# Transformer block: attention, convolution, product-key experts and a gated per-layer embedding

A Trainium2 kernel in Tile, and a series of changes to it. Each change is traced through the code, then its result is given.

The kernel takes 512 tokens in four blocks of 128 through RMS norm, attention beside a gated convolution, a product-key expert layer and a closing gated embedding. Most large products run as three float32r matmuls in `mm3` on high and low halves that `Stream.split`, `split_u` or `split_v` prepares from DMA-loaded weights. Blocks 0 and 1 gather expert rows through `bg`, a background queue stepped between other work, while blocks 2 and 3 run densely over 128 chunks of 128 experts, with hidden chunks kept in `ring` or in DRAM as `gad`. Apart from `gp`, PSUM is handed out by `bank`, which rotates through the one-slot tags of a group, each group with its own counter. Tile derives the semaphores and gives each tile its slot at its first write, once the readers of the slot's former tile are done.

## The inputs

The reference program's inputs, by name, type and shape:

~~~text
x: float32 [1, 512, 2048]
p: float32 [1, 1, 512, 256]
g_mix: float32 [1, 2048]
w_in: float32 [1, 2048, 8704]
g_q: float32 [1, 128]
g_k: float32 [1, 128]
conv_w: float32 [1, 3, 1024]
w_attn_out: float32 [1, 1024, 2048]
w_conv_out: float32 [1, 1024, 2048]
w_out: float32 [1, 2048, 2048]
g_ffn: float32 [1, 2048]
w_peer_q: float32 [1, 2048, 2048]
peer_sub_keys: float32 [1, 8, 2, 128, 128]
peer_u: float32 [1, 16384, 2048]
peer_v: float32 [1, 16384, 2048]
g_ple: float32 [1, 2048]
w_ple: float32 [1, 256, 2048]
w_ple_gate: float32 [1, 2048, 2048]
~~~

## The kernel

This version passes the check below. Parts that the changes do not touch are left out, as marked.

~~~python
from contextlib import ExitStack
import numpy as np
import concourse.bass as bass
import concourse.tile as tile
from concourse import mybir
from concourse._compat import with_exitstack
F32 = mybir.dt.float32
F32R = mybir.dt.float32r
BF16 = mybir.dt.bfloat16
I32 = mybir.dt.int32
U32 = mybir.dt.uint32
AF = mybir.ActivationFunctionType
ALU = mybir.AluOpType
AX = mybir.AxisListType
P = 128
D = 2048
S = 512
NB = S // P
KC = D // P
HD = 128
NQ, NKV = 8, 2
ATTN_W = 1024
KV_W = 256
CONV_W = 1024
OFF_CH = ATTN_W + 2 * KV_W
OFF_CB = OFF_CH + CONV_W
OFF_CC = OFF_CB + CONV_W
OFF_GA = OFF_CC + CONV_W
OFF_GC = OFF_GA + D
W_IN = OFF_GC + D
PH = 8
TOPK = 16
PLE = 256
EPS = 1e-6
GRID_W = 64
NE = 16384
KKY = 2
WSG = 1
BGQ = 2.2
WSR = 8
BGA = 1.0
BGE = 0
LA = 24
BGV = 1.5
WSP = 8
WS0 = 4
BGF = 1.6
EV0 = 2
BG0 = 1.2
BGU = 1.33
BGP = 2.3
WSL = 0
BG1 = 2.2
BG2 = 1.5
BGD = 1.7
STEP = 2.45
VB = 7
WSH = 8
LAGC = 8
AHEAD = 3
NACT = 1
NROWS = 4
@with_exitstack
def block_kernel(ctx: ExitStack, tc: tile.TileContext, a, out):
    nc = tc.nc
    ctx.enter_context(tc.manual_schedule())
    def pool(name, bufs=1, **kw):
        return tc.tile_pool(name=name, bufs=bufs, **kw)
    cp = ctx.enter_context(pool("const"))
    wp = ctx.enter_context(pool("wts", side="right"))
    dp = ctx.enter_context(pool("dram", space=bass.MemoryType.DRAM))
    pp = ctx.enter_context(pool("psum", space=bass.MemoryType.PSUM))
    LOW, HIGH = ("b0", "b1", "b2", "b3"), ("b4", "b5", "b6", "b7")
    highs = ExitStack()
    high = [highs.enter_context(pool("psum_high", space=bass.MemoryType.PSUM))]
    every = [LOW + HIGH]
    banks_used = {}
    def bank(name, group=None):
        group = group or every[0]
        i = banks_used[group] = banks_used.get(group, -1) + 1
        tag = group[i % len(group)]
        return (pp if tag in LOW else high[0]).tile([P, 512], F32, name=name, tag=tag, bufs=1)
    class Stream:
        def __init__(self):
            self.items, self.loaded, self.parts, self.halves = [], 0, [], []
            self.used, self.share, self.turn = 0, 0, 0
        def restart(self, share):
            self.__init__()
            self.done, self.share = 0, share
        def add(self, w, k0, kn, n0, nn, raw=False, tile_of=None):
            self.items.append((w, k0, kn, n0, nn, raw, tile_of))
        def load(self, n=4):
            while self.loaded < len(self.items):
                w, k0, kn, n0, nn, raw, tile_of = self.items[self.loaded]
                if self.loaded >= self.used + getattr(tile_of, "depth", n):
                    break
                t = tile_of() if tile_of else wp.tile([P, kn * nn], F32, name="wraw", tag="wraw", bufs=4)
                src = w(k0, kn, n0, nn)
                if len(src.shape) == 4:
                    nc.sync.dma_start(t.rearrange("p (g k n) -> p g k n", g=src.shape[1], n=nn), src)
                else:
                    nc.sync.dma_start(t.rearrange("p (k n) -> p k n", k=kn), src)
                t = t.rearrange("p (k n) -> p k n", k=kn)
                kp = kn if raw else 512 // nn
                first = len(self.parts)
                for k in range(0, kn, kp):
                    self.parts.append((t[:, k:k + kp, :], raw))
                self.halves.append((first, kp, kn))
                self.loaded += 1
        def split(self, upto):
            for i in range(getattr(self, "done", 0), min(upto + 1, len(self.parts))):
                t, raw = self.parts[i]
                if not raw:
                    sh = [P, t.shape[1], t.shape[2]]
                    h = wp.tile(sh, F32R, name="wh", tag="wh", bufs=4)
                    l = wp.tile(sh, F32R, name="wl", tag="wl", bufs=4)
                    nc.scalar.activation(h, t, AF.Copy)
                    self.turn = self.turn % 8 + self.share
                    (nc.gpsimd if self.turn >= 8 else nc.vector).tensor_sub(l, t, h.bitcast(F32))
                    self.parts[i] = ((h, l), raw)
                self.done = i + 1
        def next(self):
            self.load()
            first, kp, kn = self.halves[self.used]
            self.used += 1
            self.load()
            stream = self
            class Piece:
                def __getitem__(self, j):
                    i = first + j // kp
                    stream.split(i + AHEAD)
                    t, raw = stream.parts[i]
                    if raw:
                        return t[:, j % kp, :]
                    return t[0][:, j % kp, :], t[1][:, j % kp, :]
            return Piece()
    class Ring:
        depth = 4 + 2 * NROWS - 1
        def __init__(self):
            self.i = 0
        def __call__(self):
            i = self.i % (4 + 2 * NROWS)
            self.i += 1
            if i < 4:
                return wp.tile([P, 1024], F32, name="wraw", tag="wraw", bufs=4)
            if i % 2 == 0:
                self.t = rows("wring")
            return self.t[:, i % 2 * 1024:(i % 2 + 1) * 1024]
    def laid(name, kn0, nn0, off=0):
        w = a[name]
        def piece(k0, kn, n0, nn):
            j, n = k0 // kn0, kn // kn0
            assert nn == nn0 and (n0 - off) % nn == 0 and n * kn0 == kn and j * kn0 == k0
            i = (n0 - off) // nn
            if n == 1:
                return w[i, j].rearrange("p (k n) -> p k n", n=nn)
            return w[i, j:j + n].rearrange("g p (k n) -> p g k n", n=nn)
        return piece
# ... lines 159 to 165 left out
    w_pg, w_pl = laid("w_ple_gate", 2, 512), laid("w_ple", 2, 512)
    def cols_f(w, kt, n0, raw=False, tile_of=None):
        for k0 in range(0, kt, 4):
            ws.add(w, k0, 4, n0, 256, raw, tile_of)
    def cols_t(w, kt, n0):
        for k0 in range(0, kt, 2):
            ws.add(w, k0, 2, n0, 512)
    for first in (True, False):
# ... lines 174 to 187 left out
        for h in range(PH):
            cols_f(w_pq, KC, 256 * h, first)
    def mm3(ps, ah, al, bh, bl, first, last):
        nc.tensor.matmul(ps, ah, bh, start=first, stop=False)
        nc.tensor.matmul(ps, ah, bl, start=False, stop=False)
        nc.tensor.matmul(ps, al, bh, start=False, stop=last)
    ident = cp.tile([P, P], F32, name="ident")
    nc.gpsimd.memset(ident, 0.0)
    nc.gpsimd.affine_select(out=ident, in_=ident, compare_op=ALU.not_equal, fill=1.0, base=0,
                            pattern=[[-1, P]], channel_multiplier=1)
    def bcast(src, n):
        return bass.AP(tensor=src.tensor, offset=src.offset, ap=[[0, P], [1, n]])
    def rstd_of(ss, n, scale, dst, tmp_pool, nm):
        v = tmp_pool.tile([P, n], F32, name=nm + "v", tag="nt_v")
        r = tmp_pool.tile([P, n], F32, name=nm + "r", tag="nt_r")
        q = tmp_pool.tile([P, n], F32, name=nm + "q", tag="nt_q")
        nc.vector.tensor_scalar(v, ss, scale, EPS, op0=ALU.mult, op1=ALU.add)
        nc.scalar.activation(r, v, AF.Sqrt)
        nc.vector.reciprocal(r, r)
        nc.vector.tensor_mul(q, r, r)
        nc.vector.tensor_mul(q, q, v)
        nc.vector.tensor_scalar(q, q, -0.5, 1.5, op0=ALU.mult, op1=ALU.add)
        nc.vector.tensor_mul(dst, r, q)
    sm = ctx.enter_context(pool("small"))
    def transposed(src, hT, lT, b, nm):
        get = src if callable(src) else lambda q4: src[:, q4 * 512:(q4 + 1) * 512]
        ahead = [get(0), get(1)]
        late = []
        for q4 in range(4):
            s_ = ahead.pop(0)
            ps = bank(nm, LOW + HIGH[:2])
            for j in range(4):
                nc.tensor.transpose(ps[:, j * P:(j + 1) * P], s_[:, j * P:(j + 1) * P], ident)
            if q4 + 2 < 4:
                ahead.append(get(q4 + 2))
            pv = ps.rearrange("p (j t) -> p j t", t=P)
            hs = hT[:, q4 * 4:q4 * 4 + 4, b * P:(b + 1) * P]
            nc.scalar.activation(hs, pv, AF.Copy)
            late.append((lT[:, q4 * 4:q4 * 4 + 4, b * P:(b + 1) * P], pv, hs))
            if q4:
                l, p0_, h0_ = late.pop(0)
                nc.vector.tensor_sub(l, p0_, h0_.bitcast(F32))
        l, p0_, h0_ = late.pop(0)
        nc.vector.tensor_sub(l, p0_, h0_.bitcast(F32))
    def turner(srcs, gain, tile_of, group=None, keep=None):
        scaled = {}
        def scale(q4):
            if q4 < 4:
                cs_ = slice(q4 * 512, (q4 + 1) * 512)
                for i, (x, r, dst, b) in enumerate(srcs):
                    t = scaled[q4, i] = tile_of()
                    nc.vector.scalar_tensor_tensor(t, x[:, cs_], r, gain[:, cs_], op0=ALU.mult, op1=ALU.mult)
                    if keep is not None and i == 0:
                        nc.scalar.activation(keep[:, cs_], t, AF.Copy)
        def turn(q4):
            if q4 < 4:
                pss = []
                def evict():
                    (x, r, dst, b), ps = pss.pop(0)
                    pv = ps.rearrange("p (j t) -> p j t", t=P)
                    d = [y[:, q4 * 4:q4 * 4 + 4, b * P:(b + 1) * P] for y in dst]
                    nc.scalar.activation(d[0], pv, AF.Copy)
                    if len(d) > 1:
                        nc.vector.tensor_sub(d[1], pv, d[0].bitcast(F32))
                banks = group(q4) if callable(group) else group
                for i, src in enumerate(srcs):
                    if banks and len(pss) == len(banks):
                        evict()
                    t = scaled.pop((q4, i))
                    ps = bank("tq", banks)
                    for j in range(4):
                        nc.tensor.transpose(ps[:, j * P:(j + 1) * P], t[:, j * P:(j + 1) * P], ident)
                    pss.append((src, ps))
                scale(q4 + 2)
                while pss:
                    evict()
        scale(0)
        scale(1)
        turn(0)
        return turn
    xv = a["x"][0].rearrange("(b p) d -> b p d", p=P)
    TB = 2 * P
    TR = S - P
    u_t, v_t = a["peer_u"][0], a["peer_v"][0]
    gd = dp.tile([16, P, P, 16], F32, name="gd")
    gad = dp.tile([LA - LAGC, P, TB], F32, name="gad")
    x1d = dp.tile([2, P, D], F32, name="x1d")
    x2d = dp.tile([P, D], F32, name="x2d")
    idxA, gateA, dots, rsA, gp, x2A = {}, {}, {}, {}, [], {}
    def block_tiles(p_, b):
        idxA[b] = p_.tile([P, P], I32, name=f"idx{b}")
        gateA[b] = p_.tile([P, P], F32, name=f"gateA{b}")
        dots[b] = p_.tile([P, P], F32, name=f"dots{b}")
    def rows(nm="rows"):
        return rp.tile([P, D], F32, name=nm, tag="rows", bufs=NROWS)
    tbufs = [4]
    def tmp(shape, dt=F32, nm="t1"):
        return lt.tile([P] + shape, dt, name=nm, tag="t1", bufs=tbufs[0])
    def tA_pair():
        return [lta.tile([P, KC, P], F32R, name="tA" + s, tag="tA" + s) for s in "HL"]
    ssq = sm.tile([P, 4, 4], F32, name="ssq3")
    def square(x, acc):
        junk = sm.tile([P, 512], BF16, name="junk")
        nc.scalar.activation(junk, x, AF.Square, accum_out=acc)
    class Bg:
        def __init__(self):
            self.gens, self.ahead, self.out, self.credit = [], [], 0, 0.0
        def add(self, g):
            self.gens.append(g)
        def fill(self):
            while self.gens:
                s = getattr(self, "held", None) or next(self.gens[0], None)
                self.held = None
                if s is None:
                    self.gens.pop(0)
                elif self.out + s[0] > NROWS:
                    self.held = s
                    return
                else:
                    s[2]()
                    self.ahead.append(s)
                    self.out += s[0]
        def settle(self):
            while self.ahead:
                self.step(False)
        def step(self, fill=True):
            if fill:
                self.fill()
            if not self.ahead:
                return False
            s = self.ahead.pop(0)
            s[3]()
            self.out -= s[0]
            self.credit -= s[1]
            return True
        def __call__(self, us):
            self.credit = min(self.credit + us, 30.0)
            while self.credit > 0 and self.step():
                pass
        def drain(self):
            while self.step():
                pass
    bg = Bg()
    def gather(dst, src, ix):
        nc.gpsimd.indirect_dma_start(out=dst, out_offset=None, in_=src,
                                     in_offset=bass.IndirectOffsetOnAxis(ap=ix, axis=0))
# ... lines 334 to 336 left out
            def issue_h2():
                g.extend([rows("gffn1"), rows("x1")])
                nc.gpsimd.dma_start(g[0], bcast(a["g_ffn"], D))
                nc.gpsimd.dma_start(g[1], x1d[1])
            def consume_h2():
                for q in range(4):
                    cs_ = slice(q * 512, (q + 1) * 512)
                    nc.vector.scalar_tensor_tensor(gp[0][:, cs_], g[1][:, cs_], rsA[b], g[0][:, cs_],
                                                   op0=ALU.mult, op1=ALU.mult)
# ... lines 346 to 348 left out
            def issue(k=k, t=t):
                t.append(rows())
                gather(t[0], u_t, idxA[b][:, k:k + 1])
            def consume(k=k, t=t):
                nc.vector.scalar_tensor_tensor(t[0], t[0], 1.0, gp[0], op0=ALU.mult, op1=ALU.mult,
                                               accum_out=dots[b][:, k:k + 1])
            yield 1, STEP, issue, consume
    def v_steps(b):
        def start():
            nc.scalar.activation(dots[b], dots[b], AF.Gelu)
            nc.vector.tensor_mul(dots[b], dots[b], gateA[b])
        for k in range(P):
            t = []
            def issue(k=k, t=t):
                t.append(rows())
                gather(t[0], v_t, idxA[b][:, k:k + 1])
            def consume(k=k, t=t):
                if k == 0:
                    start()
                    nc.vector.tensor_scalar_mul(gp[0], t[0], dots[b][:, :1])
                else:
                    nc.vector.scalar_tensor_tensor(gp[0], t[0], dots[b][:, k:k + 1], gp[0],
                                                   op0=ALU.mult, op1=ALU.add)
            yield 1, STEP, issue, consume
        x = []
        def issue_x():
            x.append(rows("x2"))
            nc.gpsimd.dma_start(x[0], x1d[b])
# ... lines 377 to 386 left out
    def w_out(srcs, xts, us):
        nb = len(xts)
        ssn = sm.tile([P, nb, 4], F32, name="ssn", tag="ssn")
# ... lines 390 to 404 left out
        ssr = sm.tile([P, nb], F32, name="ssr", tag="ssr")
        rs1 = sm.tile([P, nb], F32, name="rs1", tag="rs1")
# ... lines 407 to 409 left out
    def load_gffn(t):
        nc.sync.dma_start(t, bcast(a["g_ffn"], D))
        return t
    io16 = cp.tile([P, TOPK], BF16, name="io16")
    nc.gpsimd.iota(io16, pattern=[[1, TOPK]], base=0, channel_multiplier=0,
                   allow_small_or_imprecise_dtypes=True)
    io128 = cp.tile([P, P], F32, name="io128")
    nc.gpsimd.iota(io128, pattern=[[1, P]], base=0, channel_multiplier=0,
                   allow_small_or_imprecise_dtypes=True)
    def load_keys(kt):
        nc.sync.dma_start(kt, a["peer_keys_cols"])
        return kt.rearrange("p (q t) -> p q t", t=P)
# ... lines 422 to 432 left out
    class Sel:
        def __init__(self, nb):
            self.nb = nb
            self.tv = lt.tile([P, nb, PH, TOPK], F32, name="tv", tag="tv")
            self.ij = [lt.tile([P, nb, P], F32, name=f"ij{s}", tag=f"ij{s}") for s in range(2)]
            self.gate = lt.tile([P, nb, P], F32, name="gate", tag="gate")
        def head(self, h, hp):
            nb, tv = self.nb, self.tv
            def t_(shape, dt, n, bufs=1):
                return lt.tile([P, nb] + shape, dt, name=n, tag=n, bufs=bufs)
# ... lines 443 to 452 left out
            z2 = lt.tile([P, nb, 100], F32, name="z2", tag="z")
# ... lines 454 to 485 left out
        def finish(self):
# ... lines 487 to 492 left out
            gs = lt.tile([P, nb * PH], F32, name="gs", tag="gs")
# ... lines 494 to 496 left out
    def scores(h, psA, psB, sel, blk):
        qA = tmp([256], nm="qa")
        nc.scalar.activation(qA, psA[:, :256], AF.Copy)
        hp = lt.tile([P, sel.nb, 2, P], F32, name="hp", tag="hp", bufs=2)
        if psB:
            qB = lt.tile([P, 2, TB], F32, name="qb", tag="h2B", bufs=6)
# ... lines 503 to 530 left out
        bg.add(u_steps(blk, h))
    def peer_q(tA, tB, sel, blk, us, before=None):
        run = []
        def advance():
            for g in list(run):
                if next(g, 0) == 0:
                    run.remove(g)
# ... lines 538 to 559 left out
        def rest():
            while run:
                advance()
                yield 3.0
        return rest()
    def finish_A(b, sel):
        sel.finish()
        nc.vector.tensor_copy(gateA[b], sel.gate[:, 0, :])
        bg.add(v_steps(b))
# ... lines 569 to 573 left out
    hR = [actp.tile([P, KC, TR], F32R, name="hR" + s) for s in "HL"]
# ... lines 575 to 578 left out
    HW_ = P + 2
    x1_0 = fp.tile([P, D], F32, name="x1_0")
    h0 = [fp.tile([P, KC, P], F32R, name="h0" + s) for s in "HL"]
    conv0 = [fp.tile([P, 8, P], F32R, name="conv0" + s) for s in "HL"]
    attn0 = [fp.tile([P, 8, P], F32R, name="attn0" + s) for s in "HL"]
    kT = ap_.tile([P, NKV, S], F32, name="kT")
    vsb = ap_.tile([P, NB, KV_W], F32, name="vsb")
    cosT = ap_.tile([P, NB, HD], F32, name="cosT")
    sinT = ap_.tile([P, NB, HD], F32, name="sinT")
    gqk = ap_.tile([P, 2, HD], F32, name="gqk")
    cwT = ap_.tile([P, 24], F32, name="cwT")
    halo = ap_.tile([P, 8], F32, name="halo")
    def h_of(b):
        return (h0, 0) if b == 0 else (hR, (b - 1) * P)
    def tokens_by_512(blocks, us=0, also=None, group=None):
        pss = [bank("qkv", group) for _ in blocks]
        for kt in range(8):
            w = ws.next()
            for j in range(2):
                k = kt * 2 + j
                for ps, b in zip(pss, blocks):
                    (xh, xl), t0 = h_of(b)
                    mm3(ps, xh[:, k, t0:t0 + P], xl[:, k, t0:t0 + P], w[j][0], w[j][1], k == 0, k == KC - 1)
            if also:
                also()
            bg(us)
        return pss
    with pool("p0", side="right") as p0:
        gmix = p0.tile([P, D], F32, name="gmix")
        xs = [x1_0] + [rows("x0") for _ in range(NB - 1)]
        for b in range(NB):
            if b:
                nc.sync.dma_start(xs[b], xv[b])
            else:
# ... lines 613 to 615 left out
                warm = sm.tile([P, 1], F32, name="warm", tag="rs0", bufs=4)
# ... lines 617 to 626 left out
        crow = p0.tile([24, P], F32, name="crow")
        nc.sync.dma_start(crow, a["conv_w"][0].rearrange("k (c p) -> (k c) p", p=P))
        def rms_x(b):
            sq = p0.tile([P, D], BF16, name="sq0")
            ss = sm.tile([P, 2], F32, name="ss0", bufs=2)
            rs = sm.tile([P, 1], F32, name="rs0", bufs=4)
            n = 2 if b == 0 else 1
            for x in range(n):
                cs_ = slice(x * (D // n), (x + 1) * (D // n))
                nc.scalar.activation(sq[:, cs_], xs[b][:, cs_], AF.Square, accum_out=ss[:, x:x + 1])
            if n == 2:
                nc.vector.tensor_add(ss[:, :1], ss[:, :1], ss[:, 1:])
            rstd_of(ss[:, :1], 1, 1.0 / D, rs, sm, "n0")
            return rs
        def scale_x(b, rs, eng):
            hb = rows("hb") if b == 0 else xs[b]
            if b == 0:
                for q in range(4):
                    cs_ = slice(q * 512, (q + 1) * 512)
                    eng.scalar_tensor_tensor(hb[:, cs_], xs[b][:, cs_], rs, gmix[:, cs_], op0=ALU.mult, op1=ALU.mult)
            elif eng is nc.gpsimd:
                eng.tensor_scalar_mul(hb, xs[b], rs)
                eng.tensor_mul(hb, hb, gmix)
            else:
                eng.scalar_tensor_tensor(hb, xs[b], rs, gmix, op0=ALU.mult, op1=ALU.mult)
            return hb
        def turn_x(b, hb):
            (hH, hL), t0 = h_of(b)
            transposed(hb, hH, hL, t0 // P, "tp0")
# ... lines 656 to 658 left out
        r2 = rms_x(2)
        hb2 = scale_x(2, r2, nc.gpsimd)
        turn_x(1, hb1)
        ws.split(2)
        hb3 = scale_x(3, rms_x(3), nc.gpsimd)
        qps = tokens_by_512([0], group=HIGH[2:])
        turn_x(2, hb2)
        qps += tokens_by_512([0], group=HIGH[2:])
        turn_x(3, hb3)
        ps = bank("cw", LOW)
        nc.tensor.transpose(ps[:, :24], crow, ident[:24, :24])
        nc.vector.tensor_copy(cwT, ps[:, :24])
    h0fs = ExitStack()
    h0f = h0fs.enter_context(pool("h0f", side="right")).tile([P, KC, HW_], F32, name="h0f")
    for c in range(0, KC, 4):
        cs_ = slice(c, c + 4)
        nc.gpsimd.tensor_add(h0f[:, cs_, :P], h0[0][:, cs_, :].bitcast(F32), h0[1][:, cs_, :].bitcast(F32))
    nc.gpsimd.tensor_add(h0f[:, :, P:], hR[0][:, :, :HW_ - P].bitcast(F32), hR[1][:, :, :HW_ - P].bitcast(F32))
    def norm_rope(qp, x, nb, nh, b0, gi):
        n = nb * nh
        ss = sm.tile([P, n], F32, name="ssq", tag="ssq")
        rs = sm.tile([P, n], F32, name="rsq", tag="rsq")
        xf = x.rearrange("p b h d -> p (b h d)")
        x3 = x.rearrange("p b h d -> p (b h) d")
        r = qp.tile([P, nb, nh, HD], F32, name="rot", tag="t1")
        nc.scalar.activation(r.rearrange("p b h d -> p (b h d)"), xf, AF.Square)
        nc.vector.reduce_sum(ss, r.rearrange("p b h d -> p (b h) d"), axis=AX.X)
        rstd_of(ss, n, 1.0 / HD, rs, sm, "nq")
        nc.vector.tensor_mul(x3, x3, rs[:, :, None].to_broadcast([P, n, HD]))
        nc.vector.tensor_mul(x3, x3, gqk[:, None, gi, :].to_broadcast([P, n, HD]))
        yield
# ... lines 690 to 700 left out
        yield
    def turned(parts, dst):
        ps = bank("qkt", att_banks[0])
        n = len(parts)
        for j, t in enumerate(parts):
            nc.tensor.transpose(ps[:, j * P:(j + 1) * P], t, ident)
        nc.scalar.activation(dst, ps[:, :n * P].rearrange("p (j t) -> p j t", t=P), AF.Copy)
    sc = HD ** -0.5
    att_banks, conv_banks = [None], [None]
    def att_steps(qT, nq):
        with pool("soft", side="right") as sp:
            PT, prev, avq = {}, [], []
            def finish(h, b, pr):
# ... lines 714 to 716 left out
                if b == 0:
                    PT[h] = sp.tile([P, 4, nq * P], F32, name="PT", bufs=2)
# ... lines 719 to 722 left out
            def av(h):
                ps = bank("av", att_banks[0])[:, :nq * P]
                kv = h // 4
                for j in range(4):
                    nc.tensor.matmul(ps, vsb[:, j, kv * HD:(kv + 1) * HD], PT[h][:, j, :],
                                     start=(j == 0), stop=(j == 3))
                nc.scalar.activation(qT[:, h, :], ps, AF.Copy)
            for h in range(NQ):
                for b in range(nq):
# ... lines 732 to 735 left out
                    mx = sm.tile([P, 1], F32, name="mx", bufs=2)
                    sum_ = sm.tile([P, 1], F32, name="sum", bufs=2)
                    pr = sp.tile([P, S], F32, name="pr", bufs=3)
# ... lines 739 to 751 left out
            yield
    def conv_bank(tiles, x, nt, nm, us):
        ps = bank(nm, conv_banks[0])[:, :nt]
        for k0 in (0, 8):
# ... lines 756 to 765 left out
    def conv_steps(x, nt, out_, us):
        no = out_[0].shape[2]
        with pool("cv") as cv:
            for c in range(8):
                got = []
                yield from conv_bank(got, x, nt, "ch", us)
                u = cv.tile([P, nt], F32, name="chs", bufs=2)
# ... lines 773 to 775 left out
                o = cv.tile([P, no], F32, name="cvo", bufs=2)
# ... lines 777 to 790 left out
                nc.vector.tensor_sub(out_[1][:, c, :], o, out_[0][:, c, :].bitcast(F32))
    def side_by_side(main, other, every, us):
        live = True
        for i, _ in enumerate(main):
            if live and i % every == 0:
                live = next(other, 0) is None
                bg(us)
        while live:
            live = next(other, 0) is None
    def att0():
        with pool("qk0", side="right") as qp:
            qk = qp.tile([P, 1, NQ, HD], F32, name="qk")
            kk = qp.tile([P, NB, NKV, HD], F32, name="kk")
# ... lines 804 to 821 left out
    qT0 = fp.tile([P, NQ, P], F32, name="qT0")
# ... lines 823 to 825 left out
    h0fs.close()
    def attn_parts(qT, dst):
        for c in range(0, NQ, 2):
            nc.scalar.activation(dst[0][:, c:c + 2, :], qT[:, c:c + 2, :], AF.Copy)
            nc.vector.tensor_sub(dst[1][:, c:c + 2, :], qT[:, c:c + 2, :], dst[0][:, c:c + 2, :].bitcast(F32))
# ... lines 831 to 873 left out
    gp.append(gps.enter_context(pool("psum_rows", space=bass.MemoryType.PSUM)).tile([P, D], F32, name="gp"))
    tA = [lt.tile([P, KC, P], F32, name="tA", tag="tAH")]
    turn = turner([(x1_0, rs[:, 0:1], tA, 0)], gffn, lambda: lt.tile([P, 512], F32, name="h2T", bufs=3),
# ... lines 877 to 891 left out
    convR = [mp.tile([P, 8, TR], F32R, name="convR" + s) for s in "HL"]
    qts = ExitStack()
    qT = qts.enter_context(pool("qT", side="right")).tile([P, NQ, TR], F32, name="qT")
    def att_rest():
        with pool("qk", side="right") as qp:
            qk = qp.tile([P, NB - 1, NQ, HD], F32, name="qk")
# ... lines 898 to 915 left out
    attnR = [mb.tile([P, NQ, TR], F32R, name="attnR" + s) for s in "HL"]
# ... lines 917 to 921 left out
    mrg = mrs.enter_context(pool("mrg", side="right")).tile([P, KC, TR], F32, name="mrg")
    with pool("mix2") as m2:
        for p_ in range(8):
            sg = {}
            for nm, xh, xl, kt in (("ga", hH, hL, KC), ("gc", hH, hL, KC), ("ya", attnH, attnL, 8),
# ... lines 927 to 937 left out
                for n in range(2):
# ... lines 939 to 942 left out
                    elif nm == "gc":
                        sg["gc", n] = m2.tile([P, TR], F32, name="sgc", bufs=2)
# ... lines 945 to 955 left out
    accB = [ac.tile([P, D], F32, name=f"accB{b}") for b in range(2)]
    block_tiles(ac, 1)
    ring = ac.tile([P, 9, TB], F32, name="ring")
    mns = ExitStack()
    mn = mns.enter_context(pool("main"))
    picks = mn.tile([P, 4, TB], F32, name="picks")
    pickT = [picks[:, i, :] for i in range(4)]
    def tB_pair():
        return [mn.tile([P, KC, TB], F32R, name="tB" + s, tag="tB" + s) for s in "HL"]
    lts = ExitStack()
    lta = lts.enter_context(pool("tA"))
    x1_1 = lta.tile([P, D], F32, name="x1_1")
# ... lines 968 to 981 left out
    keysT = load_keys(lt.tile([P, D], F32, name="keysT", tag="k8"))
# ... lines 983 to 986 left out
    turn = turner([(accB[0], rs[:, 1:2], tB, 0), (accB[1], rs[:, 2:3], tB, 1), (x1_1, rs[:, 0:1], tA, 0)], gffn,
                  lambda: lt.tile([P, 512], F32, name="h2B", tag="h2B", bufs=6))
# ... lines 989 to 994 left out
    def prepare():
        nonlocal dn
        yield from sel_rest
        finish_A(1, sel)
        yield 3.0
        for b in range(2):
            ps = bank("pkt", ("b2",))
            for i, t in enumerate((sel.ij[0], sel.ij[1], sel.gate)):
                nc.tensor.transpose(ps[:, i * P:(i + 1) * P], t[:, 1 + b, :], ident)
            for i in range(3):
                nc.scalar.activation(pickT[i][:, b * P:(b + 1) * P], ps[:, i * P:(i + 1) * P], AF.Copy)
        nc.scalar.mul(pickT[3], pickT[0], -1.0)
        lts.close()
        dn = dns.enter_context(pool("dense"))
        yield 1.0
        def one_hots(t0):
            oj = dn.tile([P, 4, P], F32, name="oj", tag="vraw", bufs=4)
            oi = dn.tile([P, 4, P], F32, name="oi", tag="vh" if t0 % 8 else "vl", bufs=VB)
            for i in range(NACT):
                nc.scalar.activation(oi[:, i, :], io128, AF.Abs, bias=pickT[3][:, t0 + i:t0 + i + 1])
            for i in range(NACT):
                nc.scalar.activation(oi[:, i, :], oi[:, i, :], AF.Relu, bias=pickT[2][:, t0 + i:t0 + i + 1],
                                     scale=-4.0)
            nc.vector.tensor_tensor(oj, pickT[1][:, t0:t0 + 4, None].to_broadcast([P, 4, P]),
                                    io128[:, None, :].to_broadcast([P, 4, P]), op=ALU.is_equal)
            for i in range(NACT, 4):
                t = slice(t0 + i, t0 + i + 1)
                (nc.gpsimd if i == NACT else nc.vector).tensor_scalar(
                    oi[:, i, :], io128, pickT[0][:, t], pickT[2][:, t], op0=ALU.is_equal, op1=ALU.mult)
            return oj, oi
        nxt = [one_hots(4 * i) for i in range(3)]
        for tg in range(16):
            st = dn.tile([P, P, 16], F32, name="Gst", tag="G", bufs=2)
            for q in range(4):
                t0 = tg * 16 + q * 4
                oj, oi = nxt.pop(0)
                if t0 + 12 < TB:
                    nxt.append(one_hots(t0 + 12))
                ps = bank("Gp", ("b2", "b3"))
                for i in range(4):
                    nc.tensor.matmul(ps[:, i * P:(i + 1) * P], oj[:, i, :], oi[:, i, :], start=True, stop=True)
                nc.scalar.activation(st[:, :, q * 4:q * 4 + 4].rearrange("p i t -> p t i"),
                                     ps.rearrange("p (t i) -> p t i", t=4), AF.Copy)
                yield 1.3
            nc.scalar.dma_start(gd[tg], st)
    dn = None
    NCH = NE // P
    LAG = LAGC
    uq, ga, hidp, gt = {}, {}, {}, {}
    uraw, vraw, vspl = {}, {}, {}
    def load_u(c):
        for s in range(2):
            t = wp.tile([P, D // 2], F32, name="uraw", tag="wraw", bufs=4)
            nc.sync.dma_start(t, a["peer_u_cols"][c, :, s * 1024:(s + 1) * 1024])
            uraw[c, s] = t.rearrange("p (k e) -> p k e", e=P)
    def load_v(p_, q):
        t = dn.tile([P, 2, 512], F32, name="vraw", tag="vraw", bufs=4)
        nc.sync.dma_start(t, a["peer_v_tiles"][p_, q].rearrange("p (c d) -> p c d", c=2))
        vraw[p_, q] = t
    def split_v(p_, q, parts):
        t = vraw[p_, q]
        for i in parts:
            h = dn.tile([P, 512], F32R, name="vh", tag="vh", bufs=VB)
            l = dn.tile([P, 512], F32R, name="vl", tag="vl", bufs=VB)
            nc.scalar.activation(h, t[:, i, :], AF.Copy)
            (nc.vector if only[0] and i else nc.gpsimd).tensor_sub(l, t[:, i, :], h.bitcast(F32))
            vspl[p_, q, i] = (h, l)
    def load_G(g8):
        t = dn.tile([P, 16, 8, 16], F32, name="G", tag="G", bufs=2)
        nc.sync.dma_start(t.rearrange("p g i t -> p g (i t)"),
                          gd[:, :, g8 * 8:(g8 + 1) * 8, :].rearrange("g j i t -> j g (i t)"))
        gt[g8] = t
    def split_u(c, q):
        t = uraw[c, q // 2][:, q % 2 * 4:q % 2 * 4 + 4, :]
        h = wp.tile([P, 4, P], F32R, name="uh", tag="wh", bufs=4)
        l = wp.tile([P, 4, P], F32R, name="ul", tag="wl", bufs=4)
        nc.scalar.activation(h, t, AF.Copy)
        (nc.gpsimd if q == 3 or (c < LA and q == 1) else nc.vector).tensor_sub(l, t, h.bitcast(F32))
        uq[c, q] = (h, l)
    def A(c, q, ps):
        h, l = uq.pop((c, q))
        for j in range(4):
            k = q * 4 + j
            mm3(ps, h[:, j, :], l[:, j, :], tB[0][:, k, :], tB[1][:, k, :], k == 0, k == KC - 1)
    def hid_of(c):
        i = c % 2
        if i == 0:
            hidp[c // 2] = [dn.tile([P, 2, TB], F32R, name="hid" + s, tag="hid" + s, bufs=4) for s in "HL"]
# ... lines 1083 to 1093 left out
    def load_ga(c):
        nc.sync.dma_start(picks[:, c % 4, :], gad[c])
# ... lines 1096 to 1110 left out
    def add_up():
        while sums:
            square(*sums.pop(0))
        while full:
            q, tb, v, last = full.pop()
            o = accB[tb][:, q * 512:(q + 1) * 512]
            nc.vector.tensor_add(o, v, o)
            if last:
                sums.append((o, ssq[:, tb, q:q + 1]))
    vq = [(2 * r + s, q) for r in range(NCH // 4) for q in range(4) for s in range(2)]
    vi = [0, 0]
    def v_load(n):
        for _ in range(n):
            if vi[0] < len(vq):
                load_v(*vq[vi[0]])
                vi[0] += 1
    def v_split(parts=(0, 1)):
        if vi[1] < len(vq):
            split_v(*vq[vi[1]], parts)
            if 1 in parts:
                del vraw[vq[vi[1]]]
                vi[1] += 1
    def last_tables():
        nonlocal gple, x2_0, praw, pT
        th = mn.tile([P, 2, D], F32, name="last", tag="tBH")
        tl = mn.tile([P, 2, 2, S], F32R, name="pT", tag="tBL")
        gple, x2_0 = th[:, 0], th[:, 1]
        pT = [tl[:, 0], tl[:, 1]]
        praw = picks.rearrange("p (j c) t -> p j (c t)", j=2)
        nc.sync.dma_start(praw, a["p_cols"].rearrange("p (j t) -> p j t", t=S))
        nc.sync.dma_start(gple, bcast(a["g_ple"], D))
        nc.sync.dma_start(x2_0, x2d)
        spare.extend(picks[:, 2 * i:2 * i + 2].rearrange("p c t -> p (c t)") for i in range(2))
        spare.extend(ring[:, 2 * i:2 * i + 2].rearrange("p c t -> p (c t)") for i in range(4))
        ws.restart(WSP)
        for first in (True, False):
            for n in range(4):
                cols_t(w_pl, 2, n * 512)
            for n in range(4):
                cols_t(w_pg, KC, n * 512)
    gple = x2_0 = praw = pT = None
    spare = []
    prep = prepare()
    only = [False]
    SP = LA - LAG
    def v_step(n):
        d = n // 2
        if n % 2 == 0:
            g = (d + 10) // 8
            if d % 8 == 6 and 1 < g < NCH // 8:
                load_G(g)
            for i in {0: (), 1: (d + 3,), 2: (d + 3,), 3: (d + 3, d + 4)}[d % 4]:
                if i < NCH:
                    hid_of(i)
        v_load(1)
        v_split((0, 1) if n % 2 == 0 else (0,))
        V(n // 8, n // 2 % 4, n % 2)
        if n % 2:
            v_split((1,))
    load_u(0)
    for q in range(4):
        split_u(0, q)
        next(prep, None)
    pa, dve = None, 0.0
    for c in range(NCH + LAG):
# ... lines 1176 to 1179 left out
        if c == LA - 5:
            for _ in prep:
                pass
            for i in range(4):
                load_ga(i)
        if c == LA - 4:
            load_G(0)
        if c == LA - 3:
            load_G(1)
        if LA - 4 < c < LA:
            v_load(1)
        if c == LA - 1:
            only[0] = True
            v_split()
            v_load(1)
            v_split()
        if c == LA:
            for i in range(4):
                hid_of(i)
            for n in range(2 * SP):
                v_step(n)
                bg(BGV)
        only[0] = c >= NCH or c == LA - 1
        if c == NCH:
            last_tables()
        if c == NCH + 2:
            ws.load()
            for j in range(2):
                nc.scalar.activation(pT[0][:, j], praw[:, j], AF.Copy)
                nc.gpsimd.tensor_sub(pT[1][:, j], praw[:, j], pT[0][:, j].bitcast(F32))
        if c == NCH + LAG - 1:
            ws.split(3)
        for q in range(4):
            if c < NCH:
                A(c, q, pa)
            if c + 1 < NCH:
                split_u(c + 1, q)
            if c < LA:
                dve += BGD
                while dve > 0:
                    dve -= next(prep, 100.0)
            if q % 2 == 1 and c >= LA:
                v_step(2 * (c - LAG) + q // 2)
            bg((BG0 if c < LA - 5 else BG0 / 3) if c < LA else BGU if c < NCH else BGV / 2)
        if c < NCH:
            t = ring[:, c % 9, :]
            nc.scalar.activation(t, pa, AF.Gelu)
            if c < SP:
                nc.scalar.dma_start(gad[c], t)
            else:
                ga[c] = t
    add_up()
    add_up()
    dns.close()
    ov = out[0].rearrange("(b p) d -> b p d", p=P)
    lps = ExitStack()
    lp = lps.enter_context(pool("ple"))
    x2 = [x2_0, None] + accB
    spare.extend(lp.tile([P, 512], F32, name="kept", bufs=6) for _ in range(6))
    def embed(blocks, ssq, us):
        nb = len(blocks)
        zH, zL = (lp.tile([P, KC, nb * P], F32R, name=nm, tag=nm) for nm in ("zH", "zL"))
        ss = sm.tile([P, nb], F32, name="ss3", tag="ss3")
        rs = sm.tile([P, nb], F32, name="rs3", tag="rs3")
        nc.vector.reduce_sum(ss, ssq, axis=AX.X)
        rstd_of(ss, nb, 1.0 / D, rs, sm, "n3")
        pws, turn = [], None
        for n in range(4):
            w = ws.next()
            ps = [bank("pw", LOW if nb > 1 else HIGH) for _ in blocks]
            for j in range(2):
                for i, b in enumerate(blocks):
                    bs = slice(b * P, (b + 1) * P)
                    mm3(ps[i], pT[0][:, j, bs], pT[1][:, j, bs], w[j][0], w[j][1], j == 0, j == 1)
            if nb > 1:
                pws.append([spare.pop() for _ in blocks])
                for i in range(nb):
                    nc.scalar.activation(pws[n][i], ps[i], AF.Copy)
            else:
                pws.append(ps)
            if n == 1:
                turn = turner([(x2[b], rs[:, i:i + 1], (zH, zL), i) for i, b in enumerate(blocks)], gple,
                              lambda: lp.tile([P, 512], F32, name="h3", tag="h3", bufs=6), LOW)
            if n > 1:
                turn(n - 1)
        turn(3)
        for n in range(4):
            ns = slice(n * 512, (n + 1) * 512)
            gts = [bank("gt", LOW) for _ in blocks]
            for k0 in range(0, KC, 2):
                w = ws.next()
                for j in range(2):
                    k = k0 + j
                    for i in range(nb):
                        bs = slice(i * P, (i + 1) * P)
                        mm3(gts[i], zH[:, k, bs], zL[:, k, bs], *w[j], k == 0, k == KC - 1)
                if n or k0 > 2:
                    bg(us)
            for i, b in enumerate(blocks):
                sg = lp.tile([P, 512], F32, name="sg3", bufs=2)
                nc.scalar.activation(sg, gts[i], AF.Sigmoid)
                nc.vector.tensor_mul(sg, pws[n][i], sg)
                nc.vector.tensor_add(x2[b][:, ns], x2[b][:, ns], sg)
                nc.sync.dma_start(ov[b][:, ns], x2[b][:, ns])
    embed([2, 3, 0], ssq[:, :3], BGP)
    bg.drain()
    gps.close()
    high[0] = ctx.enter_context(pool("psum_last", space=bass.MemoryType.PSUM))
    x2[1] = x2A[1]
    ws.share = WSL
    embed([1], ssq[:, 3:], 0)
    lps.close()
    mns.close()
_INS = ["x", "p", "g_mix", "w_in", "g_q", "g_k", "conv_w", "w_attn_out", "w_conv_out", "w_out",
        "g_ffn", "w_peer_q", "peer_sub_keys", "peer_u", "peer_v", "g_ple", "w_ple", "w_ple_gate"]
_FLAT = {"g_mix", "g_q", "g_k", "g_ffn", "g_ple"}
_PIECES = {"w_attn_out": (4, 256), "w_conv_out": (4, 256), "w_out": (2, 512), "w_peer_q": (4, 256),
# ... lines 1297 to 1306 left out
def columns_first(u):
    u = np.asarray(u).reshape(NE // P, P, KC, P)
    return np.ascontiguousarray(u.transpose(0, 3, 2, 1)).reshape(NE // P, P, D)
def pieces(w, kn, nn):
    w = np.asarray(w)
    k, n = w.shape
    w = w.reshape(k // (kn * P), kn, P, n // nn, nn)
    return np.ascontiguousarray(w.transpose(3, 0, 2, 1, 4)).reshape(n // nn, k // (kn * P), P, kn * nn)
def kernel(**inputs):
    import concourse.bacc as _bacc
# ... lines 1317 to 1319 left out
    def give(name, v):
        v = np.ascontiguousarray(v)
        arrays[f"in_{name}_dram"] = v
        aps[name] = nc.dram_tensor(f"in_{name}_dram", v.shape, mybir.dt.from_np(v.dtype),
                                   kind="ExternalInput").ap()
        if name in _FLAT:
            aps[name] = aps[name][0]
# ... lines 1327 to 1345 left out
    out = nc.dram_tensor("out_dram", (1, S, D), F32, kind="ExternalOutput").ap()
# ... lines 1347 to 1351 left out
~~~

## The check

Each version is built for the chip and then run in the instruction-level simulator with its race detector on. The run must end, and the outputs must be finite and agree with the reference within bounds. A version can fail by a data race (a PSUM bank conflict among them), a semaphore race, a deadlock, NaN or inf, wrong values, a read of memory that it has not written, or a refusal by the build. The simulator fills memory that was never written with NaN and refuses most reads of bytes that still belong to an earlier tile. Tile gives a tile its slot at its first write; tiles of one tag take their slots in the order in which the code first writes them, while other ready work may be reordered; a deadlock over slots is found when the kernel is built.

## Change 1, to the kernel above

This one passes the check and is taken as given; some later changes start from it.

~~~diff
--- before.py
+++ after.py
@@ -47,8 +47,8 @@
 BGF = 1.6
 EV0 = 2
 BG0 = 1.2
-BGU = 1.33
-BGP = 2.3
+BGU = 1.25
+BGP = 2.1
 WSL = 0
 BG1 = 2.2
 BG2 = 1.5
@@ -84,9 +84,6 @@
         def __init__(self):
             self.items, self.loaded, self.parts, self.halves = [], 0, [], []
             self.used, self.share, self.turn = 0, 0, 0
-        def restart(self, share):
-            self.__init__()
-            self.done, self.share = 0, share
         def add(self, w, k0, kn, n0, nn, raw=False, tile_of=None):
             self.items.append((w, k0, kn, n0, nn, raw, tile_of))
         def load(self, n=4):
@@ -1130,26 +1127,6 @@
             if 1 in parts:
                 del vraw[vq[vi[1]]]
                 vi[1] += 1
-    def last_tables():
-        nonlocal gple, x2_0, praw, pT
-        th = mn.tile([P, 2, D], F32, name="last", tag="tBH")
-        tl = mn.tile([P, 2, 2, S], F32R, name="pT", tag="tBL")
-        gple, x2_0 = th[:, 0], th[:, 1]
-        pT = [tl[:, 0], tl[:, 1]]
-        praw = picks.rearrange("p (j c) t -> p j (c t)", j=2)
-        nc.sync.dma_start(praw, a["p_cols"].rearrange("p (j t) -> p j t", t=S))
-        nc.sync.dma_start(gple, bcast(a["g_ple"], D))
-        nc.sync.dma_start(x2_0, x2d)
-        spare.extend(picks[:, 2 * i:2 * i + 2].rearrange("p c t -> p (c t)") for i in range(2))
-        spare.extend(ring[:, 2 * i:2 * i + 2].rearrange("p c t -> p (c t)") for i in range(4))
-        ws.restart(WSP)
-        for first in (True, False):
-            for n in range(4):
-                cols_t(w_pl, 2, n * 512)
-            for n in range(4):
-                cols_t(w_pg, KC, n * 512)
-    gple = x2_0 = praw = pT = None
-    spare = []
     prep = prepare()
     only = [False]
     SP = LA - LAG
@@ -1200,15 +1177,9 @@
                 v_step(n)
                 bg(BGV)
         only[0] = c >= NCH or c == LA - 1
-        if c == NCH:
-            last_tables()
-        if c == NCH + 2:
-            ws.load()
-            for j in range(2):
-                nc.scalar.activation(pT[0][:, j], praw[:, j], AF.Copy)
-                nc.gpsimd.tensor_sub(pT[1][:, j], praw[:, j], pT[0][:, j].bitcast(F32))
-        if c == NCH + LAG - 1:
-            ws.split(3)
+        if c == NCH + LAG - 2:
+            gple = ring[:, :8, :].rearrange("p c t -> p (c t)")
+            nc.sync.dma_start(gple, bcast(a["g_ple"], D))
         for q in range(4):
             if c < NCH:
                 A(c, q, pa)
@@ -1231,19 +1202,35 @@
     add_up()
     add_up()
     dns.close()
+    mns.close()
+    ws = Stream()
+    for first in (True, False):
+        for n in range(4):
+            cols_t(w_pl, 2, n * 512)
+        for n in range(4):
+            cols_t(w_pg, KC, n * 512)
     ov = out[0].rearrange("(b p) d -> b p d", p=P)
-    lps = ExitStack()
-    lp = lps.enter_context(pool("ple"))
-    x2 = [x2_0, None] + accB
-    spare.extend(lp.tile([P, 512], F32, name="kept", bufs=6) for _ in range(6))
-    def embed(blocks, ssq, us):
+    ws.share = WSP
+    lp = ctx.enter_context(pool("ple"))
+    ws.load()
+    x2 = [lp.tile([P, D], F32, name="x2_0"), None] + accB
+    nc.sync.dma_start(x2[0], x2d)
+    pT = [lp.tile([P, 2, S], F32R, name=nm) for nm in ("pTH", "pTL")]
+    for j in range(2):
+        praw = lp.tile([P, 512], F32, name="praw", tag="h3", bufs=6)
+        nc.sync.dma_start(praw, a["p_cols"][:, j * S:(j + 1) * S])
+        nc.scalar.activation(pT[0][:, j], praw, AF.Copy)
+        nc.gpsimd.tensor_sub(pT[1][:, j], praw, pT[0][:, j].bitcast(F32))
+    def embed(blocks, ssq, turns, us):
         nb = len(blocks)
         zH, zL = (lp.tile([P, KC, nb * P], F32R, name=nm, tag=nm) for nm in ("zH", "zL"))
         ss = sm.tile([P, nb], F32, name="ss3", tag="ss3")
         rs = sm.tile([P, nb], F32, name="rs3", tag="rs3")
         nc.vector.reduce_sum(ss, ssq, axis=AX.X)
         rstd_of(ss, nb, 1.0 / D, rs, sm, "n3")
-        pws, turn = [], None
+        pws = []
+        if nb > 1:
+            kept = lp.tile([P, nb, D], F32, name="kept")
         for n in range(4):
             w = ws.next()
             ps = [bank("pw", LOW if nb > 1 else HIGH) for _ in blocks]
@@ -1252,44 +1239,40 @@
                     bs = slice(b * P, (b + 1) * P)
                     mm3(ps[i], pT[0][:, j, bs], pT[1][:, j, bs], w[j][0], w[j][1], j == 0, j == 1)
             if nb > 1:
-                pws.append([spare.pop() for _ in blocks])
+                pws.append([kept[:, i, n * 512:(n + 1) * 512] for i in range(nb)])
                 for i in range(nb):
                     nc.scalar.activation(pws[n][i], ps[i], AF.Copy)
             else:
                 pws.append(ps)
-            if n == 1:
-                turn = turner([(x2[b], rs[:, i:i + 1], (zH, zL), i) for i, b in enumerate(blocks)], gple,
-                              lambda: lp.tile([P, 512], F32, name="h3", tag="h3", bufs=6), LOW)
-            if n > 1:
-                turn(n - 1)
-        turn(3)
+            bg(2 * us)
+        turn = turner([(x2[b], rs[:, i:i + 1], (zH, zL), i) for i, b in enumerate(blocks)], gple,
+                      lambda: lp.tile([P, 512], F32, name="h3", tag="h3", bufs=6), turns)
         for n in range(4):
             ns = slice(n * 512, (n + 1) * 512)
-            gts = [bank("gt", LOW) for _ in blocks]
+            gts = [bank("gt", LOW[:nb] if nb > 1 and n == 0 else LOW) for _ in blocks]
             for k0 in range(0, KC, 2):
+                if n == 0 and k0 % 4 == 0:
+                    turn(k0 // 4 + 1)
                 w = ws.next()
                 for j in range(2):
                     k = k0 + j
                     for i in range(nb):
                         bs = slice(i * P, (i + 1) * P)
                         mm3(gts[i], zH[:, k, bs], zL[:, k, bs], *w[j], k == 0, k == KC - 1)
-                if n or k0 > 2:
-                    bg(us)
+                bg(us)
             for i, b in enumerate(blocks):
                 sg = lp.tile([P, 512], F32, name="sg3", bufs=2)
                 nc.scalar.activation(sg, gts[i], AF.Sigmoid)
                 nc.vector.tensor_mul(sg, pws[n][i], sg)
                 nc.vector.tensor_add(x2[b][:, ns], x2[b][:, ns], sg)
                 nc.sync.dma_start(ov[b][:, ns], x2[b][:, ns])
-    embed([2, 3, 0], ssq[:, :3], BGP)
+    embed([2, 3, 0], ssq[:, :3], LOW[3:], BGP)
     bg.drain()
     gps.close()
     high[0] = ctx.enter_context(pool("psum_last", space=bass.MemoryType.PSUM))
     x2[1] = x2A[1]
     ws.share = WSL
-    embed([1], ssq[:, 3:], 0)
-    lps.close()
-    mns.close()
+    embed([1], ssq[:, 3:], LOW, 0)
 _INS = ["x", "p", "g_mix", "w_in", "g_q", "g_k", "conv_w", "w_attn_out", "w_conv_out", "w_out",
         "g_ffn", "w_peer_q", "peer_sub_keys", "peer_u", "peer_v", "g_ple", "w_ple", "w_ple_gate"]
 _FLAT = {"g_mix", "g_q", "g_k", "g_ffn", "g_ple"}
~~~

## Change 2, on top of change 1

~~~diff
--- before.py
+++ after.py
@@ -239,25 +239,19 @@
         def turn(q4):
             if q4 < 4:
                 pss = []
-                def evict():
-                    (x, r, dst, b), ps = pss.pop(0)
+                for i in range(len(srcs)):
+                    t = scaled.pop((q4, i))
+                    ps = bank("tq", group)
+                    for j in range(4):
+                        nc.tensor.transpose(ps[:, j * P:(j + 1) * P], t[:, j * P:(j + 1) * P], ident)
+                    pss.append(ps)
+                scale(q4 + 2)
+                for (x, r, dst, b), ps in zip(srcs, pss):
                     pv = ps.rearrange("p (j t) -> p j t", t=P)
                     d = [y[:, q4 * 4:q4 * 4 + 4, b * P:(b + 1) * P] for y in dst]
                     nc.scalar.activation(d[0], pv, AF.Copy)
                     if len(d) > 1:
                         nc.vector.tensor_sub(d[1], pv, d[0].bitcast(F32))
-                banks = group(q4) if callable(group) else group
-                for i, src in enumerate(srcs):
-                    if banks and len(pss) == len(banks):
-                        evict()
-                    t = scaled.pop((q4, i))
-                    ps = bank("tq", banks)
-                    for j in range(4):
-                        nc.tensor.transpose(ps[:, j * P:(j + 1) * P], t[:, j * P:(j + 1) * P], ident)
-                    pss.append((src, ps))
-                scale(q4 + 2)
-                while pss:
-                    evict()
         scale(0)
         scale(1)
         turn(0)
~~~

The change makes `turn` issue the transposes of all entries of `srcs` first and copy the results out afterwards, without the intermediate `evict` or the callable `group`. Two things are to be checked: whether every `tq` tile can be read out before `bank` hands its tag to a later tile of the same turn, and whether `scale(q4 + 2)` finds `h3` slots whose transposes are already issued.

`embed([2, 3, 0], ssq[:, :3], LOW[3:], BGP)` gives `turner` three entries and the group `("b3",)`. `bank` picks `group[i % len(group)]`, so all three `tq` tiles of a turn carry tag `b3`, which has one slot. The first entry's transposes take it. The second entry's transposes need it back, but the first tile's readers, `nc.scalar.activation(d[0], pv, AF.Copy)` and the `tensor_sub` into `d[1]`, now stand after the loop and after `scale(q4 + 2)`.

`scale(0)` and `scale(1)` have written six `h3` tiles, which fills `bufs=6`. In `turn(0)` only the first entry's transposes can run, so one slot comes free. The first tile of `scale(2)` takes it, and the second must wait for the second entry's `h3` tile.

That tile is held until its transposes run, and they wait for `b3`. `b3` waits for the `tensor_sub`. Under `tc.manual_schedule()` that instruction lies behind the waiting `scalar_tensor_tensor` of `scale(2)` on VectorE, whose queue the PSUM page of the Trainium skill calls strict FIFO. The circle is closed.

Verdict: it deadlocks.

Result: the version deadlocked.

~~~text
DeadlockException: Deadlock detected!
Tile tq_34200 (needed by I-34201, InstMatmult from kernel.py::246) is waiting for a slot of tag 'b3' of pool 'psum' (bufs=1); all of that tag's slots are held by tq_34195.
Tile h3_34212 (needed by I-34213, InstTensorScalarPtr from kernel.py::236) is waiting for a slot of tag 'h3' (without tag= or offset=, a tile's tag is its name) of pool 'ple' (bufs=6); all of that tag's slots are held by h3_34185, h3_34187, h3_34189, h3_34191, h3_34193, h3_34210.
Tile wraw_34285 (needed by I-34286, InstDMACopy from kernel.py::99) is waiting for a slot of tag 'wraw' (without tag= or offset=, a tile's tag is its name) of pool 'wts' (bufs=4); all of that tag's slots are held by wraw_34056, wraw_34100, wraw_34144, wraw_34252.
[cut]
~~~

## Change 3, on top of change 1

~~~diff
--- before.py
+++ after.py
@@ -40,16 +40,14 @@
 WSR = 8
 BGA = 1.0
 BGE = 0
-LA = 24
+LA = 48
 BGV = 1.5
 WSP = 8
 WS0 = 4
 BGF = 1.6
 EV0 = 2
 BG0 = 1.2
-BGU = 1.25
-BGP = 2.1
-WSL = 0
+BGU = 1.5
 BG1 = 2.2
 BG2 = 1.5
 BGD = 1.7
@@ -239,25 +237,19 @@
         def turn(q4):
             if q4 < 4:
                 pss = []
-                def evict():
-                    (x, r, dst, b), ps = pss.pop(0)
+                for i in range(len(srcs)):
+                    t = scaled.pop((q4, i))
+                    ps = bank("tq", group)
+                    for j in range(4):
+                        nc.tensor.transpose(ps[:, j * P:(j + 1) * P], t[:, j * P:(j + 1) * P], ident)
+                    pss.append(ps)
+                scale(q4 + 2)
+                for (x, r, dst, b), ps in zip(srcs, pss):
                     pv = ps.rearrange("p (j t) -> p j t", t=P)
                     d = [y[:, q4 * 4:q4 * 4 + 4, b * P:(b + 1) * P] for y in dst]
                     nc.scalar.activation(d[0], pv, AF.Copy)
                     if len(d) > 1:
                         nc.vector.tensor_sub(d[1], pv, d[0].bitcast(F32))
-                banks = group(q4) if callable(group) else group
-                for i, src in enumerate(srcs):
-                    if banks and len(pss) == len(banks):
-                        evict()
-                    t = scaled.pop((q4, i))
-                    ps = bank("tq", banks)
-                    for j in range(4):
-                        nc.tensor.transpose(ps[:, j * P:(j + 1) * P], t[:, j * P:(j + 1) * P], ident)
-                    pss.append((src, ps))
-                scale(q4 + 2)
-                while pss:
-                    evict()
         scale(0)
         scale(1)
         turn(0)
@@ -1201,78 +1193,61 @@
                 ga[c] = t
     add_up()
     add_up()
+    bg.drain()
+    x2A[0] = rows("x2")
+    nc.sync.dma_start(x2A[0], x2d)
     dns.close()
     mns.close()
+    gps.close()
+    high[0] = ctx.enter_context(pool("psum_last", space=bass.MemoryType.PSUM))
     ws = Stream()
-    for first in (True, False):
-        for n in range(4):
-            cols_t(w_pl, 2, n * 512)
-        for n in range(4):
-            cols_t(w_pg, KC, n * 512)
+    for n in range(4):
+        cols_t(w_pg, KC, n * 512)
+        cols_t(w_pl, 2, n * 512)
     ov = out[0].rearrange("(b p) d -> b p d", p=P)
     ws.share = WSP
     lp = ctx.enter_context(pool("ple"))
+    x2 = [x2A[0], x2A[1]] + accB
     ws.load()
-    x2 = [lp.tile([P, D], F32, name="x2_0"), None] + accB
-    nc.sync.dma_start(x2[0], x2d)
     pT = [lp.tile([P, 2, S], F32R, name=nm) for nm in ("pTH", "pTL")]
-    for j in range(2):
-        praw = lp.tile([P, 512], F32, name="praw", tag="h3", bufs=6)
-        nc.sync.dma_start(praw, a["p_cols"][:, j * S:(j + 1) * S])
-        nc.scalar.activation(pT[0][:, j], praw, AF.Copy)
-        nc.gpsimd.tensor_sub(pT[1][:, j], praw, pT[0][:, j].bitcast(F32))
-    def embed(blocks, ssq, turns, us):
+    praw = lp.tile([P, 2, S], F32, name="praw")
+    nc.sync.dma_start(praw, a["p_cols"].rearrange("p (j t) -> p j t", t=S))
+    nc.scalar.activation(pT[0], praw, AF.Copy)
+    nc.gpsimd.tensor_sub(pT[1], praw, pT[0].bitcast(F32))
+    def embed(blocks, ws, kn, ssq):
         nb = len(blocks)
-        zH, zL = (lp.tile([P, KC, nb * P], F32R, name=nm, tag=nm) for nm in ("zH", "zL"))
+        zH, zL = (lp.tile([P, KC, S], F32R, name=nm, tag=nm) for nm in ("zH", "zL"))
         ss = sm.tile([P, nb], F32, name="ss3", tag="ss3")
         rs = sm.tile([P, nb], F32, name="rs3", tag="rs3")
         nc.vector.reduce_sum(ss, ssq, axis=AX.X)
         rstd_of(ss, nb, 1.0 / D, rs, sm, "n3")
-        pws = []
-        if nb > 1:
-            kept = lp.tile([P, nb, D], F32, name="kept")
-        for n in range(4):
-            w = ws.next()
-            ps = [bank("pw", LOW if nb > 1 else HIGH) for _ in blocks]
-            for j in range(2):
-                for i, b in enumerate(blocks):
-                    bs = slice(b * P, (b + 1) * P)
-                    mm3(ps[i], pT[0][:, j, bs], pT[1][:, j, bs], w[j][0], w[j][1], j == 0, j == 1)
-            if nb > 1:
-                pws.append([kept[:, i, n * 512:(n + 1) * 512] for i in range(nb)])
-                for i in range(nb):
-                    nc.scalar.activation(pws[n][i], ps[i], AF.Copy)
-            else:
-                pws.append(ps)
-            bg(2 * us)
         turn = turner([(x2[b], rs[:, i:i + 1], (zH, zL), i) for i, b in enumerate(blocks)], gple,
-                      lambda: lp.tile([P, 512], F32, name="h3", tag="h3", bufs=6), turns)
+                      lambda: lp.tile([P, 512], F32, name="h3", bufs=9), HIGH)
         for n in range(4):
             ns = slice(n * 512, (n + 1) * 512)
-            gts = [bank("gt", LOW[:nb] if nb > 1 and n == 0 else LOW) for _ in blocks]
-            for k0 in range(0, KC, 2):
+            gts = [bank("gt", LOW) for _ in blocks]
+            for k0 in range(0, KC, kn):
                 if n == 0 and k0 % 4 == 0:
                     turn(k0 // 4 + 1)
                 w = ws.next()
-                for j in range(2):
+                for j in range(kn):
                     k = k0 + j
                     for i in range(nb):
                         bs = slice(i * P, (i + 1) * P)
                         mm3(gts[i], zH[:, k, bs], zL[:, k, bs], *w[j], k == 0, k == KC - 1)
-                bg(us)
+            pw = [bank("pw", HIGH) for _ in blocks]
+            w = ws.next()
+            for j in range(2):
+                for i, b in enumerate(blocks):
+                    bs = slice(b * P, (b + 1) * P)
+                    mm3(pw[i], pT[0][:, j, bs], pT[1][:, j, bs], w[j][0], w[j][1], j == 0, j == 1)
             for i, b in enumerate(blocks):
-                sg = lp.tile([P, 512], F32, name="sg3", bufs=2)
+                sg = lp.tile([P, 512], F32, name="sg3", bufs=3)
                 nc.scalar.activation(sg, gts[i], AF.Sigmoid)
-                nc.vector.tensor_mul(sg, pws[n][i], sg)
+                nc.vector.tensor_mul(sg, pw[i], sg)
                 nc.vector.tensor_add(x2[b][:, ns], x2[b][:, ns], sg)
                 nc.sync.dma_start(ov[b][:, ns], x2[b][:, ns])
-    embed([2, 3, 0], ssq[:, :3], LOW[3:], BGP)
-    bg.drain()
-    gps.close()
-    high[0] = ctx.enter_context(pool("psum_last", space=bass.MemoryType.PSUM))
-    x2[1] = x2A[1]
-    ws.share = WSL
-    embed([1], ssq[:, 3:], LOW, 0)
+    embed([2, 3, 0, 1], ws, 2, ssq)
 _INS = ["x", "p", "g_mix", "w_in", "g_q", "g_k", "conv_w", "w_attn_out", "w_conv_out", "w_out",
         "g_ffn", "w_peer_q", "peer_sub_keys", "peer_u", "peer_v", "g_ple", "w_ple", "w_ple_gate"]
 _FLAT = {"g_mix", "g_q", "g_k", "g_ffn", "g_ple"}
~~~

The change sets `LA` to 48, drains `bg` first, runs one four-block `embed`, and has `turn` copy out only after all its transposes. Two things are to be checked: whether each chunk is still held in `ring` or `gad` when `hid_of` needs it, and whether `turner` and `pw`, sharing `HIGH`, never need a bank whose readers come later in the code.

`LA = 48` makes `SP` 40 and gives `gad` 40 rows, so chunks 0 to 39 are stored by `nc.scalar.dma_start(gad[c], t)`. Chunks 40 to 47 stay in `ring` slots 4 to 8 and 0 to 2. Trip 48 first calls `hid_of` on 0 to 3, then runs 80 `v_step` calls with `d` from 0 to 39, which reach chunk 43; chunk 48 then goes to slot 3. From there chunk `i` is taken at `d = i - 3` or `d = i - 4`, in trip `i + 5` or `i + 4`. Its slot is rewritten in trip `i + 9`, so each chunk is read in time.

`bg.drain()` and `gps.close()` come before `psum_last` opens. A turn has four entries, which draw each of the four `HIGH` tags once, and all four tiles are copied out before `turn` returns. `scale(0)` and `scale(1)` use eight of nine `h3` slots, and `scale(2)` follows the issued transposes of all four entries.

`turn(3)` runs at `k0 = 8` of `n = 0`, before the first `pw`. Each `pw` is read by `tensor_mul` before the next `n` draws again, and `gts` has `LOW` alone.

Verdict: it passes the check.

Result: the version passed the check.

## Change 4, on top of change 3

~~~diff
--- before.py
+++ after.py
@@ -40,7 +40,7 @@
 WSR = 8
 BGA = 1.0
 BGE = 0
-LA = 48
+LA = 24
 BGV = 1.5
 WSP = 8
 WS0 = 4
@@ -210,7 +210,7 @@
         late = []
         for q4 in range(4):
             s_ = ahead.pop(0)
-            ps = bank(nm, LOW + HIGH[:2])
+            ps = bank(nm)
             for j in range(4):
                 nc.tensor.transpose(ps[:, j * P:(j + 1) * P], s_[:, j * P:(j + 1) * P], ident)
             if q4 + 2 < 4:
@@ -276,7 +276,7 @@
         return [lta.tile([P, KC, P], F32R, name="tA" + s, tag="tA" + s) for s in "HL"]
     ssq = sm.tile([P, 4, 4], F32, name="ssq3")
     def square(x, acc):
-        junk = sm.tile([P, 512], BF16, name="junk")
+        junk = wp.tile([P, 512], F32, name="junk", tag="wl", bufs=4)
         nc.scalar.activation(junk, x, AF.Square, accum_out=acc)
     class Bg:
         def __init__(self):
~~~

The change returns `LA` to 24, lets `transposed` rotate over the default bank group, and moves the `junk` of `square` to the `wl` tag of `wp`. Two things are to be checked: whether `junk` always finds a `wl` slot whose readers are already issued, and whether `transposed` never reaches a bank in which `qps` still awaits its reader.

`junk` is written by one instruction, `nc.scalar.activation(junk, x, AF.Square, accum_out=acc)`, and `square` hands it to no reader, so its `wl` slot comes free when that activation ends. The printed caller `add_up` stands far behind the `p0` block, and the break comes in `p0`.

The two `tokens_by_512([0], group=HIGH[2:])` calls place their `qkv` tiles in `b6` and `b7`. The lines from there to `nc.vector.tensor_copy(cwT, ps[:, :24])` do not read `qps`, so both banks, one slot each, stay held past the block. `transposed` now draws from the eight default tags, four per block. `turn_x(2, hb2)` and `turn_x(3, hb3)` draw eight in a row after the first `qkv` tile, so one `tp0` tile falls on `b6`.

Its transposes wait for the `qkv` tile's reader. `nc.scalar.activation(hs, pv, AF.Copy)` and the `tensor_sub` on `p0_` wait for those transposes. By the PSUM page of the Trainium skill only ScalarE and VectorE read PSUM, each through a strict FIFO. The reader of `qps` comes later in the code, which under `tc.manual_schedule()` puts it behind one of these two stalled instructions, so `b6` is never released.

Verdict: it deadlocks.

Result: the version deadlocked.

~~~text
DeadlockException: Deadlock detected!
Tile tp0_586 (needed by I-587, InstMatmult from kernel.py::215) is waiting for a slot of tag 'b6' of pool 'psum_high' (bufs=1); all of that tag's slots are held by qkv_287.
Tile wraw_677 (needed by I-678, InstDMACopy from kernel.py::97) is waiting for a slot of tag 'wraw' (without tag= or offset=, a tile's tag is its name) of pool 'wts' (bufs=4); all of that tag's slots are held by wraw_525, wraw_541, wraw_557, wraw_643.
If the tiles on a line above must be live at the same time, raise bufs= for their tag or give some of them another tag.
  line 1305, in kernel: with tile.TileContext(nc) as tc:
~~~

## Change 5, on top of change 3

~~~diff
--- before.py
+++ after.py
@@ -40,7 +40,7 @@
 WSR = 8
 BGA = 1.0
 BGE = 0
-LA = 48
+LA = 24
 BGV = 1.5
 WSP = 8
 WS0 = 4
@@ -276,7 +276,7 @@
         return [lta.tile([P, KC, P], F32R, name="tA" + s, tag="tA" + s) for s in "HL"]
     ssq = sm.tile([P, 4, 4], F32, name="ssq3")
     def square(x, acc):
-        junk = sm.tile([P, 512], BF16, name="junk")
+        junk = wp.tile([P, 512], F32, name="junk", tag="wl", bufs=4)
         nc.scalar.activation(junk, x, AF.Square, accum_out=acc)
     class Bg:
         def __init__(self):
@@ -650,11 +650,11 @@
         turn_x(1, hb1)
         ws.split(2)
         hb3 = scale_x(3, rms_x(3), nc.gpsimd)
-        qps = tokens_by_512([0], group=HIGH[2:])
+        qps = tokens_by_512([0])
         turn_x(2, hb2)
-        qps += tokens_by_512([0], group=HIGH[2:])
+        qps += tokens_by_512([0])
         turn_x(3, hb3)
-        ps = bank("cw", LOW)
+        ps = bank("cw")
         nc.tensor.transpose(ps[:, :24], crow, ident[:24, :24])
         nc.vector.tensor_copy(cwT, ps[:, :24])
     h0fs = ExitStack()
~~~

The change returns `LA` to 24, moves the `junk` of `square` to the `wl` tag, and lets both `tokens_by_512([0])` calls and `cw` draw from the default bank group. Two things are to be checked: whether the banks that `qps` holds stay clear of those `transposed` and `cw` take before `qps` is read, and whether `junk` always finds a `wl` slot whose readers are already issued.

`tokens_by_512([0])` without a group draws from the eight default tags, a group that no earlier printed line draws from, so the first `qkv` tile takes `b0` and the second `b1`. Each tag has one slot, and the rest of the `p0` block does not read `qps`. `transposed` keeps its own counter over `LOW + HIGH[:2]`, six tags, with four draws per block. Block 0 must be turned before `tokens_by_512([0])` reads `h0`, so blocks 0, 1 and 2 use twelve draws, two full rounds. `turn_x(2, hb2)` gets `b2` to `b5` without conflict, and `turn_x(3, hb3)` starts on `b0` again.

That `tp0` tile needs the slot of the first `qkv` tile. Its transposes wait, and behind them wait `nc.scalar.activation(hs, pv, AF.Copy)` on ScalarE and the `tensor_sub` on `p0_` on VectorE. These are the only engines that read PSUM, each in strict FIFO order, as the PSUM page of the Trainium skill states. The reader of `qps` stands later in the code, which under `tc.manual_schedule()` puts it behind one of the two, so `b0` never comes free.

`junk` has one writing activation and no reader in `square`. Its printed caller `add_up` lies behind `p0`, so the circle over `b0` is met first.

Verdict: it deadlocks.

Result: the version deadlocked.

~~~text
DeadlockException: Deadlock detected!
Tile tp0_573 (needed by I-574, InstMatmult from kernel.py::215) is waiting for a slot of tag 'b0' of pool 'psum' (bufs=1); all of that tag's slots are held by qkv_287.
Tile wraw_677 (needed by I-678, InstDMACopy from kernel.py::97) is waiting for a slot of tag 'wraw' (without tag= or offset=, a tile's tag is its name) of pool 'wts' (bufs=4); all of that tag's slots are held by wraw_525, wraw_541, wraw_557, wraw_643.
If the tiles on a line above must be live at the same time, raise bufs= for their tag or give some of them another tag.
  line 1305, in kernel: with tile.TileContext(nc) as tc:
~~~
